# A change to a kernel

A Trainium2 kernel in raw Bass. Each change is traced through the code before it is run; then its result is given, and at the end why.

## The inputs

From the reference program:

~~~python
D_MODEL = 1024
BATCH = 1
SEQ = 256
DEPTH = 4
DEC_BATCH = 8
DEC_SEQ = 8
PAST_LEN = 2048
PAGE_SIZE = 128
F32 = jnp.float32
N_MIXERS = 3
N_A = (DEPTH + 2) // N_MIXERS
N_B = (DEPTH + 1) // N_MIXERS
N_C = DEPTH // N_MIXERS
EXPAND = 2
BRANCH = EXPAND * D_MODEL
CONV_W = 4
EPS = 1e-6
LRU_WIDTH = BRANCH
LRU_BLOCKS = 8
LRU_BLOCK = LRU_WIDTH // LRU_BLOCKS
LRU_C = 8.0
SSD_HEAD_DIM = 64
SSD_HEADS = BRANCH // SSD_HEAD_DIM
SSD_STATE = 128
SSD_GROUPS = 8
SSD_CONV_DIM = BRANCH + 2 * SSD_GROUPS * SSD_STATE
SSD_CHUNK = 128
HGRN_KEY_DIM = 128
HGRN_HEADS = BRANCH // HGRN_KEY_DIM
HGRN_VAL_DIM = BRANCH // HGRN_HEADS
HGRN_CHUNK = 16
N_MEM = 256
X_HEADS = 4
X_HEAD_DIM = D_MODEL // X_HEADS
kernel_name = 'hybrid_rglru_ssd_hgrn2_memxattn_step'
~~~

The reference program's inputs, by name, type and shape:

~~~text
x_prompt: float32 [1, 256, 1024]
x_sample: float32 [8, 8, 1024]
mem_prompt: float32 [1, 256, 1024]
state_rglru_conv: float32 [2, 8, 3, 2048]
state_rglru_h: float32 [2, 8, 2048]
state_ssd_conv: float32 [1, 8, 3, 4096]
state_ssd: float32 [1, 8, 32, 64, 128]
state_hgrn: float32 [1, 8, 16, 128, 128]
cache_mem_k: float32 [4, 8, 256, 4, 256]
cache_mem_v: float32 [4, 8, 256, 4, 256]
norm_g: float32 [4, 4, 1024]
mem_norm_g: float32 [4, 1024]
rg_w_in: float32 [2, 1024, 4096]
rg_conv_w: float32 [2, 4, 2048]
rg_conv_b: float32 [2, 2048]
rg_w_a: float32 [2, 8, 256, 256]
rg_b_a: float32 [2, 2048]
rg_w_x: float32 [2, 8, 256, 256]
rg_b_x: float32 [2, 2048]
rg_lambda: float32 [2, 2048]
rg_w_out: float32 [2, 2048, 1024]
ssd_w_in: float32 [1, 1024, 6176]
ssd_conv_w: float32 [1, 4, 4096]
ssd_conv_b: float32 [1, 4096]
ssd_dt_bias: float32 [1, 32]
ssd_a_log: float32 [1, 32]
ssd_d: float32 [1, 32]
ssd_norm_g: float32 [1, 2048]
ssd_w_out: float32 [1, 2048, 1024]
hg_w_in: float32 [1, 1024, 8192]
hg_lower_bounds: float32 [4, 2048]
hg_norm_g: float32 [1, 2048]
hg_w_out: float32 [1, 2048, 1024]
x_w_q: float32 [4, 1024, 1024]
x_w_k: float32 [4, 1024, 1024]
x_w_v: float32 [4, 1024, 1024]
x_w_o: float32 [4, 1024, 1024]
~~~

## The kernel

This version passes the check below. Parts that the changes do not touch are left out, as marked.

~~~python
from contextlib import ExitStack
import concourse.bass as bass
from concourse import mybir
F32 = mybir.dt.float32
F32R = mybir.dt.float32r
ALU = mybir.AluOpType
ACT = mybir.ActivationFunctionType
AX = mybir.AxisListType.X
P = 128
D = 1024
KD = D // P
BR = 2 * D
SEQ = 256
# ... lines 14 to 16 left out
NT = SEQ + NS
# ... lines 18 to 23 left out
EXT = SEQ + 3 + NB * SEG
CV = EXT - 3
SC = SEQ + 3
SLOTS = 4
HALVES = 4
# ... lines 29 to 51 left out
def parted(n):
    return sum(m < n for m in PARTED)
class Count:
# ... lines 55 to 61 left out
    def at(self, d=0):
        if self.i is None:
            return self.n + d
        return self.i * self.per + (self.n + d - self.i0 * self.per)
# ... lines 66 to 68 left out
    def did(self, ins):
        ins.then_inc(self.sem, 1)
        self.count.n += 1
    def sync(self):
        self.eng.wait_ge(self.sem, self.count.at())
def first(i):
    return isinstance(i, int)
def trunk(nc, A, RES):
    with ExitStack() as ctx:
        def sb(name, shape, dt=F32):
            return ctx.enter_context(nc.sbuf_tensor(name, shape, dt))
# ... lines 80 to 99 left out
        def past(name, n):
            _, scale, base = shared.get(name, (name, 1, 0))
            if scale > 1:
                n = n * scale
            return S(name), (n + base if base else n)
        def S(name):
            name = shared.get(name, (name,))[0]
            if name not in sems:
                sems[name] = ctx.enter_context(nc.semaphore(name))
            return sems[name]
        X = sb("X", [P, KD, NT])
        with ExitStack() as layout:
            Hh, Hl = (layout.enter_context(nc.sbuf_tensor(name, [P, KD, NT], F32R)) for name in ("Hh", "Hl"))
# ... lines 113 to 117 left out
        wh = sb("wh", [P, HALVES, 8, P], F32R)
# ... lines 119 to 124 left out
        par = sb("par", [P, 6, P])
# ... lines 126 to 130 left out
        with ExitStack() as layout:
            def lay(name, shape, dt=F32):
                return layout.enter_context(nc.sbuf_tensor(name, shape, dt))
# ... lines 134 to 141 left out
        with ExitStack() as layout:
            layout.enter_context(nc.sbuf_tensor("hg_below", [P, HG_PARTS], F32))
            hg_vm, hg_kp = (layout.enter_context(nc.sbuf_tensor(name, [P, n, P], F32R)) for name, n in (("hg_vm", NB), ("hg_kp", 2)))
            hg_vh = layout.enter_context(nc.sbuf_tensor("hg_vh", [P, 256], F32R))
        work = sb("work", [P, WORK])
        ps = ctx.enter_context(nc.psum_tensor("ps", [P, 8, 512], F32))
        def carver(start, work=work, WORK=WORK):
            at = [start]
# ... lines 150 to 170 left out
        hi_ready, lo_ready, used = S("w_hi_ready"), S("w_lo_ready"), S("w_used")
        def SU(i):
            return MIX_AT[1] + 6 * i + 2 * min(max(i - 3, 0), 4)
        SSD_OUT = {3: (0, 0), 4: (0, 1), 5: (1, 0), 6: (1, 1)}
# ... lines 175 to 230 left out
        x_rows, mem_rows, par_rows = c(3, D), c(2, D), c(6, P)
# ... lines 232 to 240 left out
        sd_in, sd_c = c(4, EXT), c(4, EXT)
# ... lines 242 to 295 left out
        def _(sp):
            blocks = Count()
# ... lines 298 to 315 left out
            def rg_store(l, i):
                cols = bass.ds(i * 256, 256)
# ... lines 318 to 326 left out
            def rg(l):
                wa, wx, w, wo = A["rg_w_a"][l], A["rg_w_x"][l], w_rg(l), A["rg_w_out"][l]
                def hist(i):
                    cols = bass.ds(i * 256, 256)
# ... lines 331 to 479 left out
            def attention(layer, stores=None):
# ... lines 481 to 494 left out
                def store_keys(h):
                    sp.wait_ge(*past("at_k_ready", layer * XH + h + 1))
                    sp.dma_start(RES["mk"][layer, 0, :, h, :].rearrange("(a p) d -> p a d", p=P), at_k[:, h % 2]).then_inc(S(f"at_k_out{h % 2}"), 16)
# ... lines 498 to 512 left out
                else:
                    query(0)
                    sp.wait_ge(*past("at_v_out", 16 * (layer + 1)))
                    sp.dma_start(at_v, RES["mv"][layer, 0].rearrange("(a p) h d -> p a (h d)", p=P)).then_inc(S("at_v_in"), 16)
# ... lines 517 to 524 left out
                sp.wait_ge(*past("h_ready", KD * (2 * layer + 2)))
# ... lines 526 to 542 left out
            attention(0, rg(0))
            attention(1, ssd())
# ... lines 545 to 554 stand in the diff
            sp.wait_ge(*past("hg_stored", GROUPS * 48))
            for h in range(2):
# ... lines 557 to 559 left out
        def _(pe):
            units = Count()
            fresh = []
            def halves(n=1):
                pe.wait_ge(hi_ready, parted(units.at(n)))
                pe.wait_ge(lo_ready, parted(units.at(n)))
            def done(mm, n=1):
                mm.then_inc(used, n)
                units.n += n
            def high(half, j):
                assert units.n % 2 == half
                return wh[:, parted(units.n) % HALVES, j]
            def low(half, j):
                assert units.n % 2 == half
                return wl[:, units.n // 2 % SLOTS, j, half * P:(half + 1) * P]
# ... lines 575 to 577 left out
            def pair_low():
                slot = units.n // 2 % SLOTS
                return lambda k: wl[:, slot, k, :].rearrange("p (h c) -> p h c", h=2)
            def three(out, wi, mh, ml, start, stop):
                pe.matmul(out, high(*wi), mh, start=start, stop=False)
                pe.matmul(out, high(*wi), ml, start=False, stop=False)
                return pe.matmul(out, low(*wi), mh, start=False, stop=stop)
            def project(bank, half, mh=Hh, ml=Hl, n=NT):
                pe.wait_ge(hi_ready, parted(units.at(1)))
                for k in range(8):
                    if fresh:
                        pe.wait_ge(*past("h_ready", fresh[0] + k + 1))
                    pe.matmul(ps[:, bank, 0:n], high(half, k), mh[:, k, 0:n], start=(k == 0), stop=False)
                    pe.matmul(ps[:, bank, 0:n], high(half, k), ml[:, k, 0:n], start=False, stop=False)
                fresh.clear()
                pe.wait_ge(lo_ready, parted(units.at(1)))
# ... lines 594 to 599 stand in the diff
                if k == KD - 1:
                    mm.then_inc(S("ssq_full"), 1)
# ... lines 602 to 623 left out
            for n, tiles in enumerate(([par_rows[:, t, :] for t in range(4)], [par_rows[:, 4, :], par_rows[0:32, 5, :]])):
                for j, tile in enumerate(tiles):
# ... lines 626 to 635 left out
            def rg(l):
                g0 = 8 * l
                def take_u(i):
# ... lines 639 to 647 stand in the diff
                def take_gate(i):
                    if g0 + i:
                        pe.wait_ge(*past("rg_gate_read", g0 + i))
                    project(2, 0)
                    project(3, 1)
# ... lines 653 to 691 left out
                def first_products(m):
                    pe.wait_ge(hi_ready, m + 2)
                    for k in range(KD):
                        pe.wait_ge(*past("h_high", k + 1))
                        for n in (m, m + 1):
                            pe.matmul(ps[:, n, 0:NT], wh[:, n, k], Hh[:, k, :], start=(k == 0), stop=False)
                    for k in range(KD):
                        pe.wait_ge(*past("h_ready", k + 1))
                        for n in (m, m + 1):
                            pe.matmul(ps[:, n, 0:NT], wh[:, n, k], Hl[:, k, :], start=False, stop=False)
                def last_product(m):
                    pe.wait_ge(lo_ready, m + 1)
                    for k in range(KD):
                        mm = pe.matmul(ps[:, m, 0:NT], low(m % 2, k), Hh[:, k, :], start=False, stop=(k == KD - 1))
                    done(mm)
                if l == 0:
# ... lines 708 to 715 left out
                    pe.wait_ge(*past("mem_ready", KD))
                    sum_squares(1, 7, NMEM)
# ... lines 718 to 724 stand in the diff
                if l == 0:
                    pe.wait_ge(*past("rs_ready", 2))
# ... lines 727 to 749 left out
                pe.wait_ge(*past("sq_ready", (2 + 12 * l) * KD + 1))
# ... lines 751 to 757 stand in the diff
                    pe.wait_ge(*past("at_v_ready", XH * 2))
# ... lines 759 to 769 left out
                def sums_of_steps():
                    pe.wait_ge(*past("consts", 2))
                    pe.wait_ge(*past("sd_dta", 1))
                    for T in range(2):
                        pe.matmul(ps[:, 5, 32 * T:32 * T + 32], upper[:], sd_ta[:, 1, T, :], start=True, stop=True)
                        pe.matmul(ps[:, 5, 96 + 32 * T:128 + 32 * T], later[:], sd_ta[:, 1, T, :], start=True, stop=True)
                    pe.matmul(ps[:, 5, 192:224], ones[:], sd_ta[:, 1, 1, :], start=True, stop=True)
                    pe.matmul(ps[64:P, 5, 64:96], s_causal[64:P], sd_ta[64:P, 1, 2, :], start=True, stop=True)
                    pe.matmul(ps[64:P, 5, 160:192], s_later[64:P], sd_ta[64:P, 1, 2, :], start=True, stop=True).then_inc(S("sd_sums_full"), 1)
                def take_bc(i, half):
                    if half == 0:
                        if i == 1:
# ... lines 782 to 793 stand in the diff
                def take_x(i, half):
                    if half == 0 and i:
                        pe.wait_ge(*past("sd_in_ready", i))
# ... lines 797 to 800 left out
                    project(2 + half, half)
                def take_z(i, half):
                    if i == 0:
                        project(6 + half, half)
                        return
                    pe.wait_ge(*past("sd_in_ready", i + 1))
                    if half:
                        pe.wait_ge(*past("sd_ht_read", i + 1))
                    project(half, half)
                def turn(j):
                    pe.wait_ge(*past("sd_f_ready", j + 1))
# ... lines 812 to 829 left out
                    pe.matmul(ps[64:P, 7, 256:320], sd_f[:, 0, SEQ:NT], sd_f[:, 1, SEQ:NT], start=True, stop=True).then_inc(S("sd_cb_full"), 1)
                def decays(j):
                    def dta(T, h, n, rows=slice(0, P)):
                        return sd_ta[rows, 1, T, 4 * j + h:4 * j + h + 1].broadcast_to([rows.stop - rows.start, n])
                    for T, bank, read in ((0, 4, "sd_xt_read"), (1, 5, "sd_xs_read")):
                        pe.wait_ge(*past(read, j + 1))
# ... lines 836 to 843 left out
                def turn_states(j):
                    for n, reads in enumerate((("sd_seg0_ready",), (), ("sd_seg1_ready", "sd_eo1_read"), ("sd_seg2_ready", "sd_eo2_read"))):
                        if n % 2 == 0:
                            pe.wait_ge(*past(f"sd_s0_in{n // 2}", j * 16 + 16))
                        for read in reads:
                            pe.wait_ge(*past(read, j + 1))
# ... lines 850 to 874 left out
                def outputs(j, t):
# ... lines 876 to 880 left out
                    for n in range(2):
                        h = 2 * t + n
                        rows = slice(64 * n, 64 * n + 64)
# ... lines 884 to 887 left out
                    own = ident[:].rearrange("p (g r) -> p g r", g=4)[:, :, 0:NL]
# ... lines 889 to 896 stand in the diff
                        rows = slice(64 + 32 * half, 96 + 32 * half)
                        xw = sd_xw[rows, 2, 2 * t:2 * t + 2, :].rearrange("p h c -> p (h c)")
                        pe.matmul(ps[:, bank, :], xw, sd_bm[rows, 4 * half:4 * half + 4, :].rearrange("p b n -> p (b n)"), start=True, stop=True).then_inc(S(f"sd_sn{n}_full"), 1)
# ... lines 900 to 905 left out
                def take_out(p, half, bank, added):
# ... lines 907 to 914 left out
                    done(mm)
                for i in range(GROUPS + 1):
                    j, projects = i - 1, i < GROUPS
                    if projects:
                        take_bc(i, 0)
# ... lines 920 to 931 stand in the diff
                        take_x(i, 0)
# ... lines 933 to 960 left out
                    if i in SSD_OUT:
# ... lines 962 to 972 stand in the diff
                        pe.wait_ge(*past("sd_sn3_read", GROUPS))
                        pe.wait_ge(*past("sd_rs_ready", GROUPS))
                    if n == 2:
# ... lines 976 to 982 stand in the diff
                        pe.wait_ge(*past("hg_q_read", i))
                    project(gfv(i), 0)
                    if i >= 2:
                        gain(i - 2, 1, 1)
                    project(gfv(i) + 1, 1)
                def take_q(i, half):
                    if i and half == 0:
                        pe.wait_ge(*past("hg_v_read", i))
                    project(qs(i) + half, half)
                def take_f(i, half):
                    pe.wait_ge(*past("hg_g_read", i + 1))
                    project(gfv(i) + half, half)
# ... lines 995 to 1006 left out
                def turn_and_score(i, h):
# ... lines 1008 to 1018 left out
                    pe.transpose(ps[0:64, 5, 256:384], hg_k[:, h, SEQ:NT], ident[:]).then_inc(S("hg_kt_full"), 1)
# ... lines 1020 to 1023 left out
                    for low in range(2):
                        for T in range(2):
                            for g in range(4):
                                c = g if low else 4 + g
                                at, w = 192 * T + P * low, P - 64 * low
# ... lines 1029 to 1031 left out
                def turn_back(i, h):
# ... lines 1033 to 1038 left out
                    for T in range(2):
                        for low in range(2):
                            at = T * P + 64 * (1 - low)
# ... lines 1042 to 1079 left out
                def take_out(quarters=range(4), ahead=0, last=True):
# ... lines 1081 to 1083 left out
                    for q in quarters:
# ... lines 1085 to 1087 left out
                        for k in range(k0, k0 + 2):
                            j = 2 * q + k - k0
                            w, wlow = wh[:, parted(n) % HALVES, j], wl[:, n // 2 % SLOTS, j, half * P:(half + 1) * P]
# ... lines 1091 to 1094 left out
                    if last:
                        done(mm)
                def take_last(half):
                    halves()
                    pe.wait_ge(*past("hg_o_ready", GROUPS))
                    for t in range(4):
                        for k in range(2):
                            mm = three(ps[:, bank_of[4 * half + t], 0:NT], (half, 2 * t + k), Oh16[:, 14 + k, :], Ol16[:, 14 + k, :], False, k == 1)
# ... lines 1103 to 1109 stand in the diff
                take_f(0, 1)
                for T in range(3):
                    take_v(0, T)
                for i in range(1, GROUPS):
                    j = i - 1
                    take_g(i)
# ... lines 1116 to 1170 left out
            def attention(L):
# ... lines 1172 to 1245 left out
                def cache_scores(n):
# ... lines 1247 to 1249 left out
                    at = 256 * (b // 4) + P * a
# ... lines 1251 to 1351 left out
        def _(pool):
# ... lines 1353 to 1389 left out
            def low(n):
                slot, half = n // 2 % SLOTS, n % 2
                pool.wait_ge(hi_ready, parted(n + 1))
                for r in range(0, 8, 2):
                    src = raw[:, slot, r:r + 2, half * P:(half + 1) * P]
                    out = wl[:, slot, r:r + 2, half * P:(half + 1) * P]
                    ins = pool.tensor_tensor(out, src, wh[:, parted(n) % HALVES, r:r + 2].bitcast(F32), ALU.subtract)
                ins.then_inc(lo_ready, 1)
# ... lines 1398 to 1400 left out
        def _(act):
# ... lines 1402 to 1450 left out
            def rg(l):
# ... lines 1452 to 1523 left out
                for t in range(KD):
# ... lines 1525 to 1528 left out
                    act.activation(Y[:, t], ps[:, t, 0:NT], ACT.Copy).then_inc(S("y_added"), 1)
                    act.activation(SQ[:, t, :], ps[:, t, 0:NT], ACT.Square).then_inc(S("sq_ready"), 1)
            def ssd():
                def rows_of_steps():
                    act.wait_ge(*past("sd_dth_full", 1))
                    act.activation(sd_dth, ps[:, 4, 0:NT], ACT.Copy).then_inc(S("sd_dth_read"), 1)
                def steps_of_time():
                    act.wait_ge(*past("sd_dt_abs", 1))
                    act.activation(sd_tw[:, 1], sd_tw[:, 1], ACT.Exp, scale=-1.0).then_inc(S("sd_dt_exp"), 1)
                    act.wait_ge(*past("in_head", 48))
                    act.activation(alog, alog, ACT.Exp).then_inc(S("sd_a"), 1)
                def sums_of_steps():
                    act.wait_ge(*past("sd_sums_full", 1))
                    w = sd_ta.rearrange("p c t h -> p c (t h)")
                    steps.did(act.activation(w[:, 2, 0:64], ps[:, 5, 0:64], ACT.Copy))
                    steps.did(act.activation(w[64:P, 2, 64:96], ps[64:P, 5, 64:96], ACT.Copy))
                    steps.did(act.activation(w[:, 3, 0:64], ps[:, 5, 96:160], ACT.Exp))
                    steps.did(act.activation(w[64:P, 3, 64:96], ps[64:P, 5, 160:192], ACT.Exp))
                    act.activation(w[:, 4, 0:32], ps[:, 5, 192:224], ACT.Exp).then_inc(S("sd_sums_read"), 1)
                def take_in(i):
                    act.wait_ge(used, SU(i) + 4)
                    if i:
# ... lines 1551 to 1556 stand in the diff
                def sigmoids(i):
                    act.wait_ge(*past("sd_conv_done", i + 1))
                    if i:
                        act.wait_ge(*past("sd_y1_read", i))
                    steps.did(act.activation(sd_sig[:, :, 0:SEQ], sd_c[:, :, 0:SEQ], ACT.Sigmoid))
                    act.activation(sd_sig[:, :, SEQ:NT].rearrange("p t (b s) -> p t b s", b=NB), samples(sd_c, SC)[:, :, :, 0:NL], ACT.Sigmoid).then_inc(S("sd_sig_ready"), 1)
                def root_of(j):
                    act.wait_ge(*past("sd_ssq_full", j + 1))
                    steps.did(act.activation(sd_rs, ps[:, 7, 0:NT], ACT.Ln, bias=eps_c, scale=1.0 / 256))
                    steps.sync()
                    act.activation(sd_rs, sd_rs, ACT.Exp, scale=-0.5).then_inc(S("sd_rs_ready"), 1)
                def o_high(j):
# ... lines 1569 to 1572 left out
                    act.activation(Oh[:, o:o + 2, :], sd_y, ACT.Copy).then_inc(S("sd_o_high"), 1)
# ... lines 1574 to 1585 left out
                def states(j):
                    if j == 0:
                        act.wait_ge(*past("at_v_out", 16 * 2))
                    for n in range(4):
                        act.wait_ge(*past(f"sd_st{n}_full", j + 1))
                        act.activation(sd_st[:, n // 2, 4 * (n % 2):4 * (n % 2) + 4, :], ps[:, ST_BANK[n], :].rearrange("p (b c) -> p b c", b=4), ACT.Copy).then_inc(S(f"sd_st{n}_read"), 1)
                def from_states(j):
                    act.wait_ge(*past("sd_raw_full", j + 1))
                    act.activation(sd_sq, ps[:, 7, :].rearrange("p (a c) -> p a c", a=4), ACT.Copy).then_inc(S("sd_raw_read"), 1)
                def prompt_states(j):
                    act.wait_ge(*past("sd_sf_full", j + 1))
                    act.activation(sd_s1, ps[:, 4, 0:256].rearrange("p (t c) -> p t c", t=2), ACT.Copy).then_inc(S("sd_s1_read"), 1)
                    if j:
                        act.wait_ge(*past("sd_stored", j * 48))
                    act.activation(sd_sf, ps[:, 4, 256:512].rearrange("p (t c) -> p t c", t=2), ACT.Copy).then_inc(S("sd_sf_read"), 1)
# ... lines 1601 to 1604 left out
                def first_out(i, h):
                    act.wait_ge(used, SU(i) + 7 + h)
                    for t in range(2):
                        act.activation(Y[:, ssd_tile(SSD_OUT[i][1], h, t)], ps[:, 2 + t, 0:NT], ACT.Copy).then_inc(S("y_added"), 1)
                for i in range(GROUPS):
# ... lines 1610 to 1618 left out
                    if j >= 0:
                        act.wait_ge(*past("sd_bt_full", j + 1))
                        act.activation(sd_bt[:, 0:2, :], ps[:, 6, 0:256].rearrange("p (a n) -> p a n", a=2), ACT.Copy).then_inc(S("sd_bt_read"), 1)
# ... lines 1622 to 1628 left out
                    ahead(u + 3)
                    take_in(i)
# ... lines 1631 to 1636 stand in the diff
                    act.preload_act_table_set(SIG_SET)
                    gate(i)
# ... lines 1639 to 1643 left out
                    if i in SSD_OUT:
# ... lines 1645 to 1655 left out
                act.activation(sd_bt[:, 0:2, :], ps[:, 6, 0:256].rearrange("p (a n) -> p a n", a=2), ACT.Copy).then_inc(S("sd_bt_read"), 1)
# ... lines 1657 to 1668 left out
            def hg():
                def scores_by_query(i, h):
                    act.wait_ge(*past("hg_raw_full", i * 2 + (h + 1)))
                    act.activation(hg_sq[:, :, 0:192], ps[:, 4, 0:384].rearrange("p (t c) -> p t c", t=2), ACT.Copy).then_inc(S("hg_raw_read"), 1)
                def s1_copy(i, h):
                    act.wait_ge(*past("hg_s1_full", i * 2 + (h + 1)))
                    act.activation(hg_s1[h], ps[:, 5, 384:512], ACT.Copy).then_inc(S("hg_s1_read"), 1)
# ... lines 1676 to 1762 left out
            def attention(L):
# ... lines 1764 to 1797 left out
                def prompt_exp(T):
# ... lines 1799 to 1801 left out
                    for h in range(XH):
                        ins = act.activation(at_pp[:, h, :], ps[:, 2 * T + h // 2, 256 * (h % 2):256 * (h % 2) + 256], ACT.Exp,
                                             bias=at_m[:, 1 + T, h:h + 1], accum_out=at_m[:, 3 + T, h:h + 1])
# ... lines 1805 to 1807 left out
                for n in range(16):
# ... lines 1809 to 1811 left out
                    act.activation(at_kbt[:, n % 2, 0:4, :], ps[:, 4, :].rearrange("p (c m) -> p c m", c=4), ACT.Copy).then_inc(S("at_kbt0_ready"), 1)
# ... lines 1813 to 1815 left out
                for hb in range(2):
                    ins = act.activation(at_p[:, hb, :], ps[:, 7, 256 * hb:256 * hb + 256], ACT.Exp,
                                         bias=at_m[:, 5, hb:hb + 1], accum_out=at_m[:, 6, hb:hb + 1])
# ... lines 1819 to 1822 left out
                act.activation(Oh.rearrange("p (b c) n -> p b c n", c=2)[:, :, :, 0:SEQ], ps[:, 0:4, :].rearrange("p b (c m) -> p b c m", c=2),
                               ACT.Copy).then_inc(S("at_o_high"), 1)
                def keep_values(p):
                    act.wait_ge(used, NEXT_AT[L] + (10 + 2 * p if p else 2))
                    act.activation(at_vnext[:, :, 256 * p:256 * p + 256], ps[:, (5, 4, 5, 4)[p], :].rearrange("p (a d) -> p a d", a=2), ACT.Copy).then_inc(S("at_v_ready"), 1)
                if L < DEPTH - 1:
                    keep_values(0)
                for hb in range(2):
                    act.wait_ge(*past("at_kb_used", 32 * L + 24 + 8 * hb))
                    act.activation(at_so[:, hb, :], ps[:, 4 + hb, 0:256], ACT.Copy).then_inc(S("at_so_ready"), 1)
                    act.wait_ge(*past("at_so_full", 2 * L + hb + 1))
                    c0 = SEQ + 32 * hb
                    act.activation(Oh.rearrange("p (h c) n -> p c h n", c=2)[:, :, :, c0:c0 + 32],
                                   ps[:, 6 + hb, 0:256].rearrange("p (c h q) -> p c h q", c=2, h=XH), ACT.Copy).then_inc(S("at_o_high"), 1)
                for t in range(KD):
                    upto(O_AT[L] + t + 2)
                    act.wait_ge(used, O_AT[L] + t + 1)
                    act.activation(Y[:, t], ps[:, t % 4, 0:NT], ACT.Copy).then_inc(S("at_y_ready"), 1)
# ... lines 1841 to 1859 left out
            hg()
# ... lines 1861 to 1866 stand in the diff
            did, sync = steps.did, steps.sync
            wait = lambda name, n: dve.wait_ge(*past(name, n))
            tt, ts, stt = dve.tensor_tensor, dve.tensor_scalar, dve.scalar_tensor_tensor
            MUL, ADD, SUB, MAX, MIN = ALU.mult, ALU.add, ALU.subtract, ALU.max, ALU.min
            def copy(out, src):
                return ts(out, src, 1.0, None, MUL)
            def apart(v):
                return samples(v, SC)[:, :, :, 0:NL]
            def by_seq(v):
                return v[:, :, SEQ:NT].rearrange("p t (b s) -> p t b s", b=NB)
            def log1p(e, z, s, out):
                did(ts(z, e, 2.0, None, ADD))
# ... lines 1879 to 1881 left out
                did(tt(z, z, e, MUL))
# ... lines 1883 to 1896 stand in the diff
                for k in range(KD):
                    stt(Y[:, k], src[:, k], g(k), rs[:], MUL, MUL).then_inc(S("h_full"), 1)
                wait("h_full", KD * n + KD)
                dve.sem_inc(S("rs_used"), 1)
                h, l = (Oh, Ol) if n % 2 else (Hh, Hl)
                for k in range(KD):
                    wait("h_high", KD * n + k + 1)
                    tt(l[:, k, :], Y[:, k], h[:, k, :].bitcast(F32), SUB).then_inc(S("h_ready"), 1)
            def residual(root, g):
                wait("rs_ready", root + 1)
                for k in range(KD + 1):
                    if k < KD:
                        did(stt(Y[:, k], Y[:, k], g(k), rs[:], MUL, MUL))
                    if k > 0:
                        dve.wait_ge(steps.sem, steps.count.at(-1 if k < KD else 0))
                        tt(X[:, k - 1], X[:, k - 1], Y[:, k - 1], ADD).then_inc(S("x_ready"), 1)
# ... lines 1913 to 1925 left out
            for k in range(KD):
                wait("pro_full", 1 + k)
                copy(X[:, k], ps[:, X_BANK[k], 0:NT]).then_inc(S("x_ready"), 1)
            wait("pro_full", 9)
            copy(par[:, 0:4, :], ps[:, 1, :].rearrange("p (a n) -> p a n", a=4)).then_inc(S("par_read"), 1)
            wait("pro_full", 10)
            did(copy(par[:, 4, :], ps[:, 2, 0:P]))
            copy(par[:, 5, 0:32], ps[:, 2, P:P + 32]).then_inc(S("par_read"), 1)
# ... lines 1934 to 1939 left out
            stt(lam_e, lam, -1.0, lam, MUL, MAX).then_inc(S("lam_abs"), 1)
# ... lines 1941 to 1982 left out
            def rg(l):
# ... lines 1984 to 1990 left out
                def conv(i):
                    own, u, pack = rg_in[i % 2], rg_u[i % 2], rg_pack[i % 2]
                    tap = lambda k, j: par[:, 1, l * 64 + k * 16 + 2 * i + j:l * 64 + k * 16 + 2 * i + j + 1]
# ... lines 1994 to 2076 left out
            def ssd():
# ... lines 2078 to 2080 left out
                wait("h_ready", 3 * KD)
# ... lines 2082 to 2092 left out
                def time_steps():
# ... lines 2094 to 2100 left out
                    stt(sd_tw[:, 1], sd_tw[:, 0], -1.0, sd_tw[:, 0], MUL, MAX).then_inc(S("sd_dt_abs"), 1)
                    wait("sd_dt_exp", 1)
                    did(ts(sd_tw[:, 0], sd_tw[:, 0], 0.0, None, MAX))
                    log1p(sd_tw[:, 1], sd_tw[:, 2], sd_tw[:, 3], sd_tw[:, 4])
                    did(tt(sd_ta[:, 0], three_(sd_tw[:, 0]), three_(sd_tw[:, 4]), ADD))
                    wait("sd_a", 1)
                    sync()
                    stt(sd_ta[:, 1], sd_ta[:, 0], -1.0, alog.unsqueeze(1).broadcast_to([P, 3, 32]), MUL, MUL).then_inc(S("sd_dta"), 1)
                def history(i):
                    wait("sd_ht_full", i + 1)
                    if i:
                        wait("sd_in_ready", i + 1)
                    ht = ps[:, 1, 320:416].rearrange("p (t b k) -> p t b k", t=4, b=NB)
                    copy(samples(sd_in, SC)[:, :, :, 0:3], ht).then_inc(S("sd_ht_read"), 1)
# ... lines 2115 to 2129 stand in the diff
                            else:
                                did(ins)
                def pack(i):
                    if i:
                        wait("sd_so_full", i)
                    did(copy(sd_pack[:, :, 0:3], sd_in[:, :, SEQ:SEQ + 3]))
                    copy(sd_pack[:, :, 3:27].rearrange("p t (b k) -> p t b k", b=NB), samples(sd_in, SC)[:, :, :, NL:SEG]).then_inc(S("sd_in_read"), 1)
                def last_rows(j):
# ... lines 2138 to 2140 left out
                    copy(sd_so[0:27], ps[0:27, 2, :].rearrange("p (t c) -> p t c", t=4)).then_inc(S("sd_so_ready"), 1)
# ... lines 2142 to 2144 left out
                def activate(i):
                    wait("sd_sig_ready", i + 1)
                    did(tt(sd_f[:, :, 0:SEQ], sd_sig[:, :, 0:SEQ], sd_c[:, :, 0:SEQ], MUL))
                    tt(by_seq(sd_f), by_seq(sd_sig), apart(sd_c), MUL).then_inc(S("sd_f_ready"), 1)
                def col(j, c, T, rows=slice(0, P)):
                    return sd_ta[rows, c, T, 4 * j:4 * j + 4]
                def turned(j):
                    wait("sd_xt_full", j + 1)
                    tt(sd_xt[:, 0:2], heads(ps[:, 4, :], 2), wide(col(j, 0, slice(0, 2)), 64), MUL).then_inc(S("sd_xt_read"), 1)
# ... lines 2154 to 2190 left out
                def fade(j):
                    wait("sd_eo1_read", j + 1)
                    wait("sd_eo2_read", j + 1)
                    ends = sd_eo[:, :, P:192].rearrange("p t (b s) -> p t b s", b=NB)[:, :, :, NL - 1]
                    for n in range(4):
                        wait(f"sd_st{n}_full", j + 1)
                        did(tt(state(n), state(n), wide(ends[:, n // 2, 4 * (n % 2):4 * (n % 2) + 4], P), MUL))
                def outputs(j, t):
# ... lines 2199 to 2204 left out
                    stt(sd_y[:, t, :], sd_f[:, 2 + t, :], dcol[:, 2 * j + t:2 * j + t + 1], ps[:, 5 + t, 0:NT], MUL, ADD).then_inc(S(f"sd_y{t}_read"), 1)
                    wait(f"sd_y{t}_read", j + 1)
                    sync()
# ... lines 2208 to 2216 stand in the diff
                    wait("sd_rs_ready", j + 1)
                    wait("sd_yz_ready", j * 2 + 2)
                    for t in range(2):
                        ins = stt(sd_y[:, t, :], sd_y[:, t, :], par[:, 4, 32 + 2 * j + t:33 + 2 * j + t], sd_rs, MUL, MUL)
# ... lines 2221 to 2227 left out
                def add_out(unit, b, h, bank):
                    dve.wait_ge(used, unit + 1)
                    for t in range(2):
                        at = ssd_tile(b, h, t)
                        tt(Y[:, at], Y[:, at], ps[:, bank + t, 0:NT], ADD).then_inc(S("y_added"), 1)
                for i in range(GROUPS):
# ... lines 2234 to 2239 left out
                            wait("sd_sums_read", 1)
                        decays(j)
# ... lines 2242 to 2253 stand in the diff
                        outputs(j, 1)
                    if i == 5:
                        wait("y_added", Y_DONE[0] + 8)
# ... lines 2257 to 2266 stand in the diff
                finish(6)
# ... lines 2268 to 2271 left out
                fade(7)
# ... lines 2273 to 2281 stand in the diff
                    add_out(u + 4 + n, n // 2, n % 2, LAST_OUT[n])
            def hg():
                sm = slice(64, P)
                wide = lambda v, n: v.unsqueeze(len(v.shape)).broadcast_to(list(v.shape) + [n])
                r16 = restart[:, SEQ:SEQ + 16]
                wait("h_ready", 5 * KD)
                did(dve.memset(hg_A[:, :, 0:1], 0.0))
                did(dve.memset(hg_sq[:, :, 192:256], 0.0))
                def turned(i, h):
# ... lines 2291 to 2294 left out
                    did(copy(hg_kx, ps[:, 5, 256:384]))
                    copy(hg_kt, ps[:, 5, 0:256].rearrange("p (t c) -> p t c", t=2)).then_inc(S("hg_kt_read"), 1)
# ... lines 2297 to 2300 left out
                def scored(i, h):
# ... lines 2302 to 2305 left out
                    tt(hg_att[h][0:64, SEQ:NT], ps[0:64, 4, SEQ:NT], s_causal[0:64], MUL).then_inc(S("hg_att_ready"), 1)
                def last_state(i, h):
# ... lines 2308 to 2312 left out
                    stt(hg_sf[:, h, :], hg_s1[h], hg_eA[i % 2][:, 2 * h + 1, 8:9], ps[:, 4, 384:512], MUL, ADD).then_inc(S("hg_sf_read"), 1)
# ... lines 2314 to 2319 left out
                def new_state(i, h, half):
# ... lines 2321 to 2324 left out
                    tt(s0, s0, ps[:, 7, :].rearrange("p (b n) -> p b n", b=4), ADD).then_inc(S("hg_sn_read"), 1)
# ... lines 2326 to 2445 left out
            def attention(L):
# ... lines 2447 to 2522 left out
                ts(at_m[:, 5, 0:2], at_m[:, 5, 0:2], -1.0, None, MUL).then_inc(S("at_ms_ready"), 1)
# ... lines 2524 to 2527 left out
                ts(at_p[:, 1, :], at_p[:, 1, :], at_m[:, 6, 1:2], None, MUL).then_inc(S("at_p_ready"), 1)
# ... lines 2529 to 2557 left out
            hg()
# ... lines 2559 to 2572 stand in the diff
    "state_ssd": (1, NB, 32, 64, P), "state_hgrn": (1, NB, 16, P, P),
    "cache_mem_k": (DEPTH, NB, NMEM, XH, 256), "cache_mem_v": (DEPTH, NB, NMEM, XH, 256),
# ... lines 2575 to 2582 left out
OUTPUTS = {
    "y_p": (1, SEQ, D), "y_s": (NB, NL, D), "rgc_p": (2, 1, 3, BR), "rgh_p": (2, 1, BR), "sc_p": (1, 1, 3, 2 * BR),
# ... lines 2585 to 2594 left out
    ins = {n: nc.dram_tensor(n, s, F32, kind="ExternalInput").ap() for n, s in INPUTS.items()}
# ... lines 2596 to 2599 left out
~~~

## The check

Each version is built for the chip and then run in the instruction-level simulator with its race detector on. The run must end, and the outputs must be finite and agree with the reference within bounds. A version can fail by a data race, a semaphore race, a deadlock, NaN or inf, wrong values, a read of memory that it has not written, or a refusal by the build. The simulator fills memory that was never written with NaN and refuses most reads of bytes that still belong to an earlier tile.

## Change 1, to the kernel above

~~~diff
--- before.py
+++ after.py
@@ -545,10 +545,12 @@
             hg()
             attention(2)
             attention(3, rg(1))
-            sp.wait_ge(*past("y_ready", 1))
-            sp.dma_start(RES["y_p"][0].rearrange("(a p) d -> p a d", p=P), x_rows[:, 0:2, :]).then_inc(S("out_y"), 16)
-            sp.dma_start(RES["y_s"].rearrange("b l d -> (b l) d"), x_rows[64:128, 2, :]).then_inc(S("out_y"), 16)
-            sp.wait_ge(*past("out_y", 32))
+            for half in range(2):
+                cols = slice(512 * half, 512 * half + 512)
+                sp.wait_ge(*past("y_ready", KD * (half + 1)))
+                sp.dma_start(RES["y_p"][0].rearrange("(a p) d -> p a d", p=P)[:, :, cols], x_rows[:, 0:2, cols]).then_inc(S("out_y"), 16)
+                sp.dma_start(RES["y_s"].rearrange("b l d -> (b l) d")[:, cols], x_rows[64:128, 2, cols]).then_inc(S("out_y"), 16)
+            sp.wait_ge(*past("out_y", 64))
             sp.wait_ge(*past("rg_stored", 2 * GROUPS * 64))
             sp.wait_ge(*past("sd_stored", GROUPS * 48))
             sp.wait_ge(*past("sd_so_out", GROUPS * 96))
@@ -594,6 +596,22 @@
                 for k in range(8):
                     mm = pe.matmul(ps[:, bank, 0:n], low(half, k), mh[:, k, 0:n], start=False, stop=(k == 7))
                 done(mm)
+            def first_two(banks, tiles):
+                pe.wait_ge(hi_ready, parted(units.at(2)))
+                w = [wh[:, parted(units.n + m) % HALVES] for m in range(2)]
+                for k in range(KD):
+                    pe.wait_ge(*past("h_high", tiles + k + 1))
+                    for m in range(2):
+                        pe.matmul(ps[:, banks[m], 0:NT], w[m][:, k], Hh[:, k, :], start=(k == 0), stop=False)
+                for k in range(KD):
+                    pe.wait_ge(*past("h_ready", tiles + k + 1))
+                    for m in range(2):
+                        pe.matmul(ps[:, banks[m], 0:NT], w[m][:, k], Hl[:, k, :], start=False, stop=False)
+                for m in range(2):
+                    pe.wait_ge(lo_ready, parted(units.at(1)))
+                    for k in range(KD):
+                        mm = pe.matmul(ps[:, banks[m], 0:NT], low(m, k), Hh[:, k, :], start=False, stop=(k == KD - 1))
+                    done(mm)
             def sum_square(n, bank, k, width=NT):
                 pe.wait_ge(*past("sq_ready", n * KD + k + 1))
                 mm = pe.matmul(ps[:, bank, 0:width], ones[:], SQ[:, k, 0:width], start=(k == 0), stop=(k == KD - 1))
@@ -639,9 +657,13 @@
                     if g0 + i:
                         pe.wait_ge(*past("rg_u_in", g0 + i))
                         pe.wait_ge(*past("rg_ht_read", g0 + i))
-                    project(0, 0)
+                    if l and i == 0:
+                        first_two((0, 1), 6 * KD)
+                    else:
+                        project(0, 0)
                     pe.wait_ge(*past("rg_hist_in", 32 * (g0 + i + 1)))
-                    project(1, 1)
+                    if i or not l:
+                        project(1, 1)
                     for t in range(2):
                         mm = pe.transpose(ps[:, 1, 320 + 32 * t:352 + 32 * t], rg_hist[0:32, t, :], ident[0:32, 0:32])
                     mm.then_inc(S("rg_ht_full"), 1)
@@ -718,7 +740,6 @@
                     last_product(2)
                     last_product(3)
                 else:
-                    fresh.append(KD * 6)
                     take_u(0)
                     take_gate(0)
                 take_u(1)
@@ -751,7 +772,6 @@
                 turn_pack(7, 0)
                 take_last(1)
             def ssd():
-                fresh.append(2 * KD)
                 sm = slice(64, P)
                 def time_steps():
                     pe.wait_ge(*past("in_wdt", 16))
@@ -782,12 +802,16 @@
                             pe.wait_ge(*past("sd_in_ready", 1))
                         elif i:
                             pe.wait_ge(*past("sd_z_read", i))
-                        project(0, 0)
+                        if i:
+                            project(0, 0)
+                        else:
+                            first_two((0, 1), 2 * KD)
                         return
                     if i == 1:
                         pe.wait_ge(*past("sd_ht_read", 1))
                     pe.wait_ge(*past("sd_hist_in", i * 48 + 48))
-                    project(1, 1)
+                    if i:
+                        project(1, 1)
                     for t in range(4):
                         mm = pe.transpose(ps[:, 1, 320 + 24 * t:344 + 24 * t], sd_hist[0:24, t, :], ident[0:24, 0:24])
                     mm.then_inc(S("sd_ht_full"), 1)
@@ -889,8 +913,9 @@
                     for half in range(2):
                         mm = pe.matmul(ps[:, bank, 448 + 32 * half:480 + 32 * half], sd_sq[:, 2 * half + t, :], own, start=True, stop=True)
                     mm.then_inc(S(f"sd_y{t}_full"), 1)
-                def gains(j):
-                    for n, (bank, read) in enumerate(((7, None), (4, "sd_sf_read"), (5, "sd_y0_read"), (6, "sd_y1_read"))):
+                def gains(j, blocks=range(4)):
+                    for n in blocks:
+                        bank, read = ((7, None), (4, "sd_sf_read"), (5, "sd_y0_read"), (6, "sd_y1_read"))[n]
                         t, half = n // 2, n % 2
                         if read:
                             pe.wait_ge(*past(read, j + 1))
@@ -920,12 +945,14 @@
                     else:
                         pe.wait_ge(*past("sd_z_read", GROUPS))
                         take_out(2, 0, 0, 0)
-                    if i == 1:
-                        sums_of_steps()
                     if j >= 1:
+                        if i - 1 not in SSD_OUT:
+                            gains(j - 1, (2, 3))
                         sums(j - 1)
                     if projects:
                         take_bc(i, 1)
+                    if i == 1:
+                        sums_of_steps()
                     if i == 0:
                         time_steps()
                     if i == 1:
@@ -962,11 +989,12 @@
                         pe.wait_ge(*past("sd_so_ready", j + 1))
                         take_out(SSD_OUT[i][0], 0, 2, 2 * (i - 3))
                     if j >= 0:
-                        gains(j)
+                        gains(j, range(4) if i in SSD_OUT else (0, 1))
                     if i in SSD_OUT:
                         take_out(SSD_OUT[i][0], 1, 2, 2 * (i - 3) + 1)
                 sums(7)
                 take_out(2, 1, 0, 11)
+                gains(7, (2, 3))
                 pe.wait_ge(*past("sd_so_ready", GROUPS))
                 for n in range(4):
                     if n == 1:
@@ -976,7 +1004,6 @@
                         pe.wait_ge(*past("y_added", Y_DONE[0] + 24))
                     take_out(3, n % 2, LAST_OUT[n], 0)
             def hg():
-                fresh.append(4 * KD)
                 gfv, qs = (lambda i: 2 * (i % 2)), (lambda i: 2 - 2 * (i % 2))
                 def take_g(i):
                     if i:
@@ -1103,7 +1130,7 @@
                         if t < 3:
                             mm.then_inc(S("hg_out"), 1)
                     done(mm)
-                take_g(0)
+                first_two((0, 1), 4 * KD)
                 take_q(0, 0)
                 take_q(0, 1)
                 take_f(0, 0)
@@ -1551,6 +1578,14 @@
                         act.wait_ge(*past("sd_in_read", i))
                     steps.did(act.activation(sd_in[:, :, 3:SC], ps[:, 0:4, 0:SEQ], ACT.Copy))
                     act.activation(samples(sd_in, SC)[:, :, :, 3:SEG], ps[:, 0:4, SEQ:NT].rearrange("p t (b s) -> p t b s", b=NB), ACT.Copy).then_inc(S("sd_in_ready"), 1)
+                def first_tap(i):
+                    cols = (16 + i, 24 + i, 2 * i, 2 * i + 1)
+                    act.wait_ge(*past("sd_ht_read", i + 1))
+                    if i:
+                        act.wait_ge(*past("sd_f_ready", i))
+                    for t in range(4):
+                        act.activation(sd_c[:, t, 0:CV], sd_in[:, t, 0:CV], ACT.Identity, bias=par[:, 4, cols[t]:cols[t] + 1],
+                                       scale=par[:, 3, cols[t]:cols[t] + 1]).then_inc(S("sd_tap"), 1)
                 def gate(i):
                     act.wait_ge(used, SU(i) + 6)
                     act.activation(sd_z[i % 2], z_of(i), ACT.Sigmoid).then_inc(S("sd_z_sig"), 1)
@@ -1631,6 +1666,8 @@
                     ahead(u + 4)
                     if j >= 0:
                         states(j)
+                    first_tap(i)
+                    if j >= 0:
                         from_states(j)
                         prompt_states(j)
                     ahead(u + 5)
@@ -1861,6 +1898,10 @@
             attention(2)
             rg(1)
             attention(3)
+            for k in range(KD):
+                act.wait_ge(*past("yt_full", k + 1))
+                act.activation(x_rows[:, 0:2, k * P:(k + 1) * P], ps[:, k, 0:SEQ].rearrange("p (a c) -> p a c", a=2), ACT.Copy).then_inc(S("y_ready"), 1)
+                act.activation(x_rows[64:P, 2, k * P:(k + 1) * P], ps[64:P, k, SEQ:SEQ + P], ACT.Copy).then_inc(S("y_ready"), 1)
         @block.vector
         def _(dve):
             steps = Chain(dve, S("dve_steps"))
@@ -1883,14 +1924,14 @@
                 sync()
                 did(tt(s, z, z, MUL))
                 sync()
-                did(ts(out, s, 1.0 / 17, 1.0 / 15, MUL, ADD))
-                for d in (13, 11, 9, 7, 5, 3, 1):
-                    sync()
-                    did(tt(out, out, s, MUL))
-                    sync()
-                    did(ts(out, out, 1.0 / d, None, ADD))
+                did(ts(out, s, 1.0 / 17, None, MUL))
+                for d in (15, 13, 11, 9, 7, 5, 3):
+                    sync()
+                    did(stt(out, out, 1.0 / d, s, ADD, MUL))
                 sync()
-                did(stt(out, out, 2.0, z, MUL, MUL))
+                did(stt(out, out, 1.0, z, ADD, MUL))
+                sync()
+                did(ts(out, out, 2.0, None, MUL))
                 sync()
             def normal(n, root, src, g):
                 wait("rs_ready", root + 1)
@@ -2115,15 +2156,14 @@
                 def conv(i):
                     cols = (16 + i, 24 + i, 2 * i, 2 * i + 1)
                     tap = lambda k, t: par[:, 3, 32 * k + cols[t]:32 * k + cols[t] + 1]
-                    if i:
-                        history(i)
                     wait("sd_in_ready", i + 1)
                     wait("sd_ht_read", i + 1)
-                    for t in range(4):
-                        did(ts(sd_c[:, t, 0:CV], sd_in[:, t, 0:CV], tap(0, t), par[:, 4, cols[t]:cols[t] + 1], MUL, ADD))
                     for k in range(1, 4):
-                        sync()
+                        if k > 1:
+                            sync()
                         for t in range(4):
+                            if k == 1:
+                                wait("sd_tap", 4 * i + t + 1)
                             ins = stt(sd_c[:, t, 0:CV], sd_in[:, t, k:k + CV], tap(k, t), sd_c[:, t, 0:CV], MUL, ADD)
                             if k == 3 and t == 3:
                                 ins.then_inc(S("sd_conv_done"), 1)
@@ -2208,9 +2248,10 @@
                     did(tt(sd_y[:, t, P:NT], sd_y[:, t, P:NT], sd_yo[:, t, :], ADD))
                     sync()
                     tt(sd_y[:, t, :], sd_y[:, t, :], sd_z[j % 2][:, t, :], MUL).then_inc(S("sd_yz_ready"), 1)
-                def gains(j):
-                    sync()
-                    for n, bank in enumerate((7, 4, 5, 6)):
+                def gains(j, blocks=range(4)):
+                    sync()
+                    for n in blocks:
+                        bank = (7, 4, 5, 6)[n]
                         wait(f"sd_sn{n}_full", j + 1)
                         tt(state(n), state(n), ps[:, bank, :].rearrange("p (b n) -> p b n", b=4), ADD).then_inc(S(f"sd_sn{n}_read"), 1)
                 def finish(j):
@@ -2242,12 +2283,14 @@
                     if i == 0:
                         history(0)
                         time_steps()
+                    else:
+                        history(i)
+                        fade(j)
                     conv(i)
                     if j >= 0:
                         last_rows(j)
                     pack(i)
                     if j >= 0:
-                        fade(j)
                         outputs(j, 0)
                     gate(i)
                     if j >= 0:
@@ -2257,10 +2300,12 @@
                     if adds:
                         add_out(SU(i) + 6, SSD_OUT[i][1], 0, 2)
                     if j >= 0:
-                        gains(j)
+                        gains(j, range(4) if i in SSD_OUT else (0, 1))
                     if adds:
                         add_out(SU(i) + 7, SSD_OUT[i][1], 1, 2)
                     activate(i)
+                    if j >= 0 and i not in SSD_OUT:
+                        gains(j, (2, 3))
                 u = SU(GROUPS)
                 wait("y_added", Y_DONE[0] + 16)
                 add_out(u, 0, 0, 0)
@@ -2273,9 +2318,10 @@
                 last_rows(7)
                 outputs(7, 0)
                 outputs(7, 1)
-                gains(7)
+                gains(7, (0, 1))
                 finish(7)
                 add_out(u + 3, 1, 1, 0)
+                gains(7, (2, 3))
                 memory_norm(1)
                 wait("y_added", Y_DONE[0] + 24)
                 for n in range(4):
@@ -2559,14 +2605,6 @@
             attention(2)
             rg(1)
             attention(3)
-            for k in range(KD):
-                wait("yt_full", k + 1)
-                did(copy(x_rows[:, 0:2, k * P:(k + 1) * P], ps[:, k, 0:SEQ].rearrange("p (a c) -> p a c", a=2)))
-                ins = copy(x_rows[64:P, 2, k * P:(k + 1) * P], ps[64:P, k, SEQ:SEQ + P])
-                if k < KD - 1:
-                    did(ins)
-                else:
-                    ins.then_inc(S("y_ready"), 1)
 INPUTS = {
     "x_prompt": (1, SEQ, D), "x_sample": (NB, NL, D), "mem_prompt": (1, NMEM, D),
     "state_rglru_conv": (2, NB, 3, BR), "state_rglru_h": (2, NB, BR), "state_ssd_conv": (1, NB, 3, 2 * BR),
~~~

### Trace

**1. The diff in order.**
- SP tail: output split into two column halves; `y_ready` thresholds 8 and 16, `out_y` 64.
- PE `first_two`: banks 0 and 1, waits on `h_high`, `h_ready`, `w_hi_ready`, `w_lo_ready`; replaces the first two projections in `rg(1)`, `ssd` and `hg`; the `fresh.append` lines for these go.
- PE `gains(j, blocks)`: banks 5 and 6 deferred when `i` is not in `SSD_OUT`; `sums_of_steps` (bank 5) moved after `take_bc(1, 1)`.
- ACT `first_tap`: reads `sd_in` and `par`, writes `sd_c`, increments `sd_tap`; called after `take_in`, `ahead(u + 4)` and `states(j)`.
- ACT tail: writes `x_rows` in place of DVE, two `y_ready` increments per k.
- DVE `log1p`: reshaped polynomial.
- DVE `conv`: tap 0 removed, waits `sd_tap`; `history(i)` and `fade(j)` hoisted; `gains` split; the output copies removed.

**2. Output tail.** ACT increments `y_ready` twice per k. After k=3 it is 8, the threshold `KD * (half + 1)` for half 0, whose columns 0:512 are exactly tiles 0 to 3. After k=7 it is 16. Four DMAs of 16 give `out_y` 64. Each read of bank k waits `yt_full` k+1. The counts close. Older work-area users under `x_rows` are ordered through attention(3), its residual and the transposes; the printed lines show no gap.

**3. `first_two`.** At entry `units.n` is even. `low(0, k)` asserts 0, `done` raises `units.n`, then `low(1, k)` asserts 1. `hi_ready` is awaited for two units and `lo_ready` for each in turn. Two high parts fit in `HALVES = 4`. For ssd, `tiles = 2*KD`, so the waits run `h_high` 17..24 and `h_ready` 17..24, matching `KD * n + k + 1` with n=2. For hg they start at 33 and for rg(1) at 49. Does bank 1 get written before an older reader ends? `h_high` of this norm follows its root and all previous `Y` copies, so that closes. Whether ACT has made the second high part before blocking depends on its `upto`/`ahead` calls, partly left out.

**4. Split gains, PE counts.** i=1: gains(0,(0,1)). i=2: `i - 1` = 1 is not in `SSD_OUT`, so gains(0,(2,3)), then later gains(1,(0,1)). i=3: gains(1,(2,3)), then gains(2, all). i=4..6 take all four. i=7: `i - 1` = 6 is in `SSD_OUT`, nothing deferred; gains(6,(0,1)) follows. i=8: gains(6,(2,3)), gains(7,(0,1)), then gains(7,(2,3)) after `take_out(2, 1, 0, 11)`. DVE does (2,3) at the end of i=1, 2 and 7 and after `add_out(u + 3, ...)`. Every group increments each `sd_sn{n}_full` once, in order.
Can DVE and PE wait on each other? DVE at the end of i=1 waits `sd_sn2_full` 1, which needs PE past `take_bc(2, 0)`. That waits `sd_z_read` 2, associated with the z stage DVE handles before `activate(1)`. No cycle is visible. `sd_xw` is rewritten by DVE only in the next iteration, after it waited for `sd_sn3_full`. SP's store order is left out.

**5. `sums_of_steps` moved.** At i=1 it now follows `project(1, 1)`. That projection needs the high part of unit SU(1)+1, and ACT's place for its `sd_sums_full` wait is left out. DVE waits `sd_sums_read` 1 before `history(1)`; `take_bc(1, 1)` needs only `sd_ht_read` 1, from `history(0)`. No cycle is shown.

**6. `log1p`.** Start s/17; then (out + 1/15)·s, down to (out + 1/3)·s; then (out + 1)·z, then times 2. This equals 2z(1 + s/3 + ... + s⁸/17), as before. Every step has `sync()` before it. It closes.

**7. `first_tap` operands.** Identity with `[P,1]` scale and bias from `par` gives in·scale + bias, the old tap 0 expression. CV columns match the DVE form. `sd_tap` is 4i+t+1 for tile t, which DVE awaits before tap 1. For i≥1 the old readers of `sd_c` are covered by `sd_f_ready` i: DVE's `activate(i-1)` follows ACT's sigmoids. That closes the write side.

**8. `first_tap` reads of `sd_in`, i≥1.** ACT itself writes `sd_in` in `take_in(i)`, ending with `.then_inc(S("sd_in_ready"), 1)`. Is completion known before ACT reads it back? `first_tap` waits `sd_ht_read` i+1. DVE's `history(i)` has `if i: wait("sd_in_ready", i + 1)` before its increment. So for i=1, `sd_ht_read` 2 implies `sd_in_ready` 2, and ACT's copies have ended. Closed for i=1..7.

**9. The same for i=0.** `history(0)` skips that wait: it waits `sd_ht_full` 1, copies bank 1 columns 320:416 into the sample heads, and increments `sd_ht_read` to 1. PE raises `sd_ht_full` in `take_bc(0, 1)`, before `take_x(0, 0)`. ACT's `take_in(0)` starts only at `used >= SU(0) + 4`, after both x projections. So `sd_ht_read` 1 says nothing about ACT's copies and may be met before they begin.
ACT's sequence is:
- `steps.did(act.activation(sd_in[:, :, 3:SC], ...))`
- the samples copy, incrementing `sd_in_ready`
- `ahead(u + 4)`
- `act.wait_ge(*past("sd_ht_read", 1))`
- `act.activation(sd_c[:, 0, 0:CV], sd_in[:, 0, 0:CV], ...)`

`states` is skipped because j=-1. There is neither `steps.sync()` nor a wait on `sd_in_ready` here.

**10. Does the engine order it?** ACT is a strict FIFO in issue, but the Trainium skill (VectorE page, on DRAIN) says a same-engine read after write needs a semaphore, and reports a ScalarE accumulator output read stale by the next op. The kernel's `root_of` puts `steps.sync()` between `Ln` and `Exp` on `sd_rs` for this reason. Can `ahead(u + 4)` supply the order? Its body is left out, but its visible job is a weight high part, tied to `w_hi_ready`, `w_used` and raw data. Neither z projection of i=0 waits on `sd_in_ready` (`take_z(0)` returns after `project(6 + half, half)`), so PE progress likely does not carry it. The old `conv` read on DVE after explicit waits on both `sd_in_ready` and `sd_ht_read`; moving tap 0 lost the first one.

**11. Hoisted `fade` and `conv`.** `fade(j)` waits both eo reads and each `sd_st{n}_full`, as before. DVE then needs `sd_tap`, which ACT gives after `states(j)`, itself waiting on the same `sd_st` fulls. PE needs no later DVE work for these on the printed lines. No cycle appears.

**12. Weighing.** The unordered read of `sd_in` by `first_tap(0)` against ACT's own `take_in(0)` writes holds on every schedule, because no semaphore joins them. The unseen `ahead`, SP and ACT positions leave only possible deadlocks. The forecast is that the race detector reports ACT's write and read of `sd_in` in the first ssd group.

Verdict before the run: it fails with a data race (chance of passing: 17 in 100).

### Result

The version failed with a data race.

~~~text
RaceCondition: Single-core race (core 0)
READ(work) without proper synchronization with prior op WRITE(work) which is Activation instruction #352, but this READ is only synchronized with Activation instructions through #348.
Prior Instruction I-17558 : ACT Activation wait:S[w_used]>=108 out=[dt.float32@work_set+2563:[[16288, 128], [347, 4], [1, 256]]] in=[dt.float32@ps_set:[[4096, 128], [512, 4], [1, 256]], 0, 1, 0] func=ActivationFunctionType.Copy  update:S[act_steps]++1
Current Instruction I-17564 : ACT Activation wait:S[sd_ht_read]>=1 out=[dt.float32@work_set+3948:[[16288, 128], [1, 344]]] in=[dt.float32@work_set+2560:[[16288, 128], [1, 344]], dt.float32@par_set+528:[[768, 128], [1, 1]], dt.float32@par_set+400:[[768, 128], [1, 1]], 0] func=ActivationFunctionType.Identity  update:S[sd_tap]++1
~~~

## Trying a fix

Step 9 found this fault. I-17558 is the first copy of `take_in(0)`, Activation #352, and I-17564 is the first activation of `first_tap(0)`. Even with its wait `sd_ht_read` >= 1, it is synchronized with Activation only through #348. Waiting for `sd_in_ready` inside `first_tap` covers both copies for every `i`.

~~~diff
--- before.py
+++ after.py
@@ -1581,4 +1581,5 @@
                 def first_tap(i):
                     cols = (16 + i, 24 + i, 2 * i, 2 * i + 1)
+                    act.wait_ge(*past("sd_in_ready", i + 1))
                     act.wait_ge(*past("sd_ht_read", i + 1))
                     if i:
~~~

The new wait counts i + 1, which `take_in(i)` has already issued on the same queue, so it cannot block. It gives `first_tap(0)` the order that DVE's `conv` had before. Counts and space stay as they were. The main risk is a fault hidden behind the first: the split `gains`, the moved `sums_of_steps` and the new output tail all run later, and several of their partners are left out. Chance of passing: 71 in 100.

The patched version passed the check.

The run confirms that the added wait removes the reported race and that no hidden fault shows under the check; the patched version was not run on a chip. It cures the fault. That the wait "cannot block" was too strong: it can hold ACT until the samples copy has completed, but it cannot deadlock, since that copy comes before it in the same queue. For `i` >= 1 the wait repeats an order that `history(i)` already gives. No part of the change is given up: `first_tap` stays on ACT. The same wait at the end of `take_in(i)` would also do. No run tested the other hunks alone.

## Why change 1 failed

A read, even on the engine that wrote, needs a wait that follows the write's completion (on that engine an explicit drain serves too). The rule comes from the message, and the Trainium skill's VectorE page agrees. Before the change, `conv` on DVE made the tap 0 read after `wait("sd_in_ready", i + 1)`.

Harm on a chip is unclear. On ScalarE the skill page measured a stale same-engine read only for an accumulator output used as the next op's scale; its stale read of a plain tile, by a `tensor_copy` of the tail, was on DVE. On DVE one intervening op removed the effect. Here the samples copy separates the prompt copy from the read, but no printed op stands between the samples copy and the read, and `ahead` is left out. Not run on a chip.

The trace in hindsight. The forecast was right, with the right cause, in steps 9 and 10.

Step 5 is false in "`take_bc(1, 1)` needs only `sd_ht_read` 1": it also waits `sd_hist_in` 96 (1 * 48 + 48), besides the weight counts in `project`.

Step 10's dismissal of `ahead(u + 4)` was a guess at a left-out body, which the message settles. Step 3 on bank 1, step 4 on `sd_xw` and SP's stores, and steps 5 and 11 on cycles also leaned on left-out lines. The patched version keeps those parts and passed, so under the check no deadlock or race follows from them.

To carry over. When a read moves onto the engine that wrote the bytes, keep every order that the old reader's waits gave, by the same wait or by one that implies it (for that engine's own writes an explicit drain serves too). Test any substitute semaphore at trip 0, where an `if i:` may skip the wait that makes it imply the write.
